# MLP up-projection: first half of the tokens run for two weight blocks before the second half, with an extra right-side weight pool

A Trainium2 kernel in Tile, reviewed for correctness before it was run.

## The reference

~~~python
import functools
import jax, jax.numpy as jnp
from jax import lax
import numpy as np
D_MODEL = 1024
BATCH = 1
SEQ = 1024
DEPTH = 2
DEC_BATCH = 8
DEC_SEQ = 16
PAST_LEN = 128
CHUNK = 64
N_LAYERS_A = DEPTH // 2
N_LAYERS_B = DEPTH - N_LAYERS_A
HEAD_DIM = 64
N_HEADS = D_MODEL // HEAD_DIM
N_KV_HEADS = 4
GROUP = N_HEADS // N_KV_HEADS
WINDOW_A = 128
LEFT_CHUNKS_A = WINDOW_A // CHUNK
LEFT_CHUNKS_B = 8
WINDOW_B = LEFT_CHUNKS_B * CHUNK
MAX_REL = 128
N_REL = 2 * MAX_REL + 1
D_FF = 4 * D_MODEL
EPS = 1e-6
NEG = -1e30
kernel_name = "yoco_chunk_stream_encoder_step"
def rmsnorm(x, g):
    xf = x.astype(jnp.float32)
    y = xf * lax.rsqrt(jnp.mean(xf * xf, axis=-1, keepdims=True) + EPS)
    return (y * g.astype(jnp.float32)).astype(x.dtype)
def band_mask(q_pos, k_pos, left_chunks):
    qc = q_pos[:, None] // CHUNK
    kc = k_pos[None, :] // CHUNK
    return (k_pos[None, :] >= 0) & (kc <= qc) & (kc >= qc - left_chunks)
def alibi_bias(q_pos, k_pos, slopes):
    dist = jnp.abs(q_pos[:, None] - k_pos[None, :]).astype(jnp.float32)
    bias = -slopes[:, None, None] * dist[None]
    return jnp.where(band_mask(q_pos, k_pos, LEFT_CHUNKS_A)[None], bias, NEG)
def relpos_bias(q_pos, k_pos, table):
    rel = jnp.clip(q_pos[:, None] - k_pos[None, :], -MAX_REL, MAX_REL) + MAX_REL
    bias = table.astype(jnp.float32)[:, rel]
    return jnp.where(band_mask(q_pos, k_pos, LEFT_CHUNKS_B)[None], bias, NEG)
def attend(q, k, v, bias, sink):
    b, tq = q.shape[:2]
    qg = q.reshape(b, tq, N_KV_HEADS, GROUP, HEAD_DIM)
    s = jnp.einsum('bqhgd,bkhd->bhgqk', qg, k).astype(jnp.float32) * (HEAD_DIM ** -0.5)
    s = s + bias.reshape(N_KV_HEADS, GROUP, tq, -1)
    if sink is None:
        p = jax.nn.softmax(s, axis=-1)
    else:
        sk = sink.astype(jnp.float32).reshape(N_KV_HEADS, GROUP, 1, 1)
        m = jnp.maximum(jnp.max(s, axis=-1, keepdims=True), sk)
        e = jnp.exp(s - m)
        p = e / (jnp.sum(e, axis=-1, keepdims=True) + jnp.exp(sk - m))
    o = jnp.einsum('bhgqk,bkhd->bqhgd', p.astype(v.dtype), v)
    return o.reshape(b, tq, N_HEADS * HEAD_DIM)
def band_attention_prompt(q, k, v, left_chunks, bias_fn, sink):
    b, s = q.shape[:2]
    n_chunks = s // CHUNK
    pad = left_chunks * CHUNK
    band = pad + CHUNK
    k_pad = jnp.pad(k, ((0, 0), (pad, 0), (0, 0), (0, 0)))
    v_pad = jnp.pad(v, ((0, 0), (pad, 0), (0, 0), (0, 0)))
    q_chunks = q.reshape(b, n_chunks, CHUNK, N_HEADS, HEAD_DIM).swapaxes(0, 1)
    def one_chunk(args):
        c, q_c = args
        start = c * CHUNK
        k_c = lax.dynamic_slice_in_dim(k_pad, start, band, axis=1)
        v_c = lax.dynamic_slice_in_dim(v_pad, start, band, axis=1)
        q_pos = start + jnp.arange(CHUNK)
        k_pos = start - pad + jnp.arange(band)
        return attend(q_c, k_c, v_c, bias_fn(q_pos, k_pos), sink)
    out = lax.map(one_chunk, (jnp.arange(n_chunks), q_chunks))
    return out.swapaxes(0, 1).reshape(b, s, N_HEADS * HEAD_DIM)
def project_a(x, g_norm, w_qkv, g_q, g_k):
    b, t = x.shape[:2]
    qkv = rmsnorm(x, g_norm) @ w_qkv
    q, k, v = jnp.split(qkv, [N_HEADS * HEAD_DIM, (N_HEADS + N_KV_HEADS) * HEAD_DIM], axis=-1)
    q = rmsnorm(q.reshape(b, t, N_HEADS, HEAD_DIM), g_q)
    k = rmsnorm(k.reshape(b, t, N_KV_HEADS, HEAD_DIM), g_k)
    return q, k, v.reshape(b, t, N_KV_HEADS, HEAD_DIM)
def project_q_b(x, g_norm, w_q, g_q):
    b, t = x.shape[:2]
    return rmsnorm((rmsnorm(x, g_norm) @ w_q).reshape(b, t, N_HEADS, HEAD_DIM), g_q)
def shared_kv(x, g_norm, w_kv, g_k):
    b, t = x.shape[:2]
    kv = (rmsnorm(x, g_norm) @ w_kv).reshape(b, t, 2, N_KV_HEADS, HEAD_DIM)
    return rmsnorm(kv[:, :, 0], g_k), kv[:, :, 1]
def mlp(x, g_norm, w_up, w_down):
    return jnp.square(jax.nn.relu(rmsnorm(x, g_norm) @ w_up)) @ w_down
def setup_inputs(seed: int = 0) -> dict:
    key = jax.random.key(seed)
    ks = jax.random.split(key, 24)
    nrm = lambda k, shape, scale: jax.random.normal(k, shape, jnp.float32) * scale
    len_a = min(WINDOW_A, PAST_LEN)
    len_b = min(WINDOW_B, PAST_LEN)
    qkv_w = (N_HEADS + 2 * N_KV_HEADS) * HEAD_DIM
    return {
        "x_prompt": nrm(ks[0], (BATCH, SEQ, D_MODEL), 1.0),
        "x_sample": nrm(ks[1], (DEC_BATCH, DEC_SEQ, D_MODEL), 1.0),
        "cache_k_a": nrm(ks[2], (N_LAYERS_A, DEC_BATCH, len_a, N_KV_HEADS, HEAD_DIM), 1.0),
        "cache_v_a": nrm(ks[3], (N_LAYERS_A, DEC_BATCH, len_a, N_KV_HEADS, HEAD_DIM), 1.0),
        "cache_k_b": nrm(ks[4], (DEC_BATCH, len_b, N_KV_HEADS, HEAD_DIM), 1.0),
        "cache_v_b": nrm(ks[5], (DEC_BATCH, len_b, N_KV_HEADS, HEAD_DIM), 1.0),
        "g_attn": 1.0 + nrm(ks[6], (DEPTH, D_MODEL), 0.05),
        "g_mlp": 1.0 + nrm(ks[7], (DEPTH, D_MODEL), 0.05),
        "w_qkv_a": nrm(ks[8], (N_LAYERS_A, D_MODEL, qkv_w), D_MODEL ** -0.5),
        "g_q_a": 1.0 + nrm(ks[9], (N_LAYERS_A, HEAD_DIM), 0.05),
        "g_k_a": 1.0 + nrm(ks[10], (N_LAYERS_A, HEAD_DIM), 0.05),
        "sink_a": nrm(ks[11], (N_LAYERS_A, N_HEADS), 0.5),
        "w_o_a": nrm(ks[12], (N_LAYERS_A, N_HEADS * HEAD_DIM, D_MODEL), (N_HEADS * HEAD_DIM) ** -0.5),
        "g_kv": 1.0 + nrm(ks[13], (D_MODEL,), 0.05),
        "w_kv": nrm(ks[14], (D_MODEL, 2 * N_KV_HEADS * HEAD_DIM), D_MODEL ** -0.5),
        "g_k_b": 1.0 + nrm(ks[15], (HEAD_DIM,), 0.05),
        "w_q_b": nrm(ks[16], (N_LAYERS_B, D_MODEL, N_HEADS * HEAD_DIM), D_MODEL ** -0.5),
        "g_q_b": 1.0 + nrm(ks[17], (N_LAYERS_B, HEAD_DIM), 0.05),
        "rel_bias_b": nrm(ks[18], (N_LAYERS_B, N_HEADS, N_REL), 0.5),
        "w_o_b": nrm(ks[19], (N_LAYERS_B, N_HEADS * HEAD_DIM, D_MODEL), (N_HEADS * HEAD_DIM) ** -0.5),
        "w_up": nrm(ks[20], (DEPTH, D_MODEL, D_FF), D_MODEL ** -0.5),
        "w_down": nrm(ks[21], (DEPTH, D_FF, D_MODEL), D_FF ** -0.5),
    }
def reference(x_prompt, x_sample, cache_k_a, cache_v_a, cache_k_b, cache_v_b,
              g_attn, g_mlp, w_qkv_a, g_q_a, g_k_a, sink_a, w_o_a,
              g_kv, w_kv, g_k_b, w_q_b, g_q_b, rel_bias_b, w_o_b, w_up, w_down):
    slopes = 2.0 ** (-8.0 * jnp.arange(1, N_HEADS + 1, dtype=jnp.float32) / N_HEADS)
    hp, hs = x_prompt, x_sample
    seq = x_prompt.shape[1]
    t_new = x_sample.shape[1]
    pos_s = PAST_LEN + jnp.arange(t_new)
    len_a = cache_k_a.shape[2]
    len_b = cache_k_b.shape[1]
    kpos_a = jnp.concatenate([PAST_LEN - len_a + jnp.arange(len_a), pos_s])
    kpos_b = jnp.concatenate([PAST_LEN - len_b + jnp.arange(len_b), pos_s])
    keep_a = min(WINDOW_A, seq)
    keep_b = min(WINDOW_B, seq)
    alibi_fn = functools.partial(alibi_bias, slopes=slopes)
    ka_p, va_p, ka_s, va_s = [], [], [], []
    for layer in range(DEPTH):
        if layer < N_LAYERS_A:
            i = layer
            qp, kp, vp = project_a(hp, g_attn[layer], w_qkv_a[i], g_q_a[i], g_k_a[i])
            ap = band_attention_prompt(qp, kp, vp, LEFT_CHUNKS_A, alibi_fn, sink_a[i])
            ka_p.append(kp[:, seq - keep_a:])
            va_p.append(vp[:, seq - keep_a:])
            qs, ks_, vs_ = project_a(hs, g_attn[layer], w_qkv_a[i], g_q_a[i], g_k_a[i])
            k_all = jnp.concatenate([cache_k_a[i], ks_], axis=1)
            v_all = jnp.concatenate([cache_v_a[i], vs_], axis=1)
            as_ = attend(qs, k_all, v_all, alibi_bias(pos_s, kpos_a, slopes), sink_a[i])
            ka_s.append(ks_)
            va_s.append(vs_)
            hp = hp + ap @ w_o_a[i]
            hs = hs + as_ @ w_o_a[i]
        else:
            j = layer - N_LAYERS_A
            if j == 0:
                kb_p, vb_p = shared_kv(hp, g_kv, w_kv, g_k_b)
                kb_s, vb_s = shared_kv(hs, g_kv, w_kv, g_k_b)
                kb_all = jnp.concatenate([cache_k_b, kb_s], axis=1)
                vb_all = jnp.concatenate([cache_v_b, vb_s], axis=1)
            rel_fn = functools.partial(relpos_bias, table=rel_bias_b[j])
            qp = project_q_b(hp, g_attn[layer], w_q_b[j], g_q_b[j])
            ap = band_attention_prompt(qp, kb_p, vb_p, LEFT_CHUNKS_B, rel_fn, None)
            qs = project_q_b(hs, g_attn[layer], w_q_b[j], g_q_b[j])
            as_ = attend(qs, kb_all, vb_all, relpos_bias(pos_s, kpos_b, rel_bias_b[j]), None)
            hp = hp + ap @ w_o_b[j]
            hs = hs + as_ @ w_o_b[j]
        hp = hp + mlp(hp, g_mlp[layer], w_up[layer], w_down[layer])
        hs = hs + mlp(hs, g_mlp[layer], w_up[layer], w_down[layer])
    new_k_a_prompt = jnp.stack(ka_p)
    new_v_a_prompt = jnp.stack(va_p)
    new_k_a_sample = jnp.stack(ka_s)
    new_v_a_sample = jnp.stack(va_s)
    new_k_b_prompt = kb_p[:, seq - keep_b:]
    new_v_b_prompt = vb_p[:, seq - keep_b:]
    return (hp, hs, new_k_a_prompt, new_v_a_prompt, new_k_b_prompt, new_v_b_prompt,
            new_k_a_sample, new_v_a_sample, kb_s, vb_s)
_drawn_inputs = setup_inputs
def setup_inputs(seed=0):
    import zlib
    import numpy as np
    out = dict(_drawn_inputs(seed))
    spreads = {}
    factors = {'g_q_a': 4.268, 'g_q_b': 8.0, 'sink_a': 7.199}
    for name, (base, spread) in spreads.items():
        noise = np.random.default_rng([zlib.crc32(name.encode()), seed]).standard_normal(out[name].shape)
        drawn = base * np.exp(spread * noise) if base else spread * noise
        out[name] = __import__('jax').numpy.asarray(drawn.astype(out[name].dtype))
    for name, factor in factors.items():
        out[name] = (out[name] * factor).astype(out[name].dtype)
    return out
~~~

## The kernel before

This version passed the check below.

Parts that the change does not touch are left out, as marked.

~~~python
from contextlib import ExitStack, nullcontext
import numpy as np
import concourse.bass as bass
import concourse.tile as tile
from concourse import mybir
F32 = mybir.dt.float32
F32R = mybir.dt.float32r
AF = mybir.ActivationFunctionType
ALU = mybir.AluOpType
AX = mybir.AxisListType
PE = mybir.EngineType.PE
P = 128
D = 1024
KC = D // P
NT = 8
ST = NT
NTILE = NT + 1
H = 16
KV = 4
G = 4
HD = 64
FF = 4096
FB = 256
NFB = FF // FB
SIDE = (0, 1, 6, 2, 3, 4, 5)
HB = 11
RORDER = (0, 1, 5, 2, 3, 6, 4)
EPS = 1e-6
BIG = 1e30
NREL = 257
SLOPES = [float(np.float32(2.0) ** np.float32(-8.0 * h / H)) for h in range(1, H + 1)]
C_BA = 0
C_SA = 256
C_SL2 = 544
C_SLS = 560
C_OH = 564
C_W = 568
def shape_constants():
# ... lines 39 to 47 left out
    for hh in range(4):
        for b in range(2):
            r = slice(b * 64 + hh * 16, b * 64 + hh * 16 + 16)
            sa[r, b * P : (b + 1) * P] = P + i[:, None] - np.arange(P)[None, :]
            sa[r, 256 + b * 16 : 256 + b * 16 + 16] = np.abs(i[:, None] - i[None, :])
# ... lines 53 to 60 left out
class Build:
# ... lines 62 to 66 left out
    def psum(self, role, shape, name):
        pool, tag = self.roles[role]
        return pool.tile(shape, F32, tag=tag, name=name)
    def psum_pools(self, st, name, banks, roles):
        pools = {}
        for tag, (bufs, _) in banks.items():
            pools[tag] = st.enter_context(
                self.tc.tile_pool(
                    name=f"ps_{name}_{tag}", bufs=bufs, space=bass.MemoryType.PSUM,
                    reuse_waits="tile",
                )
            )
        self.roles = {r: (pools[t], t) for r, t in roles.items()}
    def pool(self, st, name, bufs=1, side=None):
        return st.enter_context(
            self.tc.tile_pool(name=name, bufs=bufs, side=side, reuse_waits="tile")
        )
    def pad(self, st, name, n, side=None):
        self.pool(st, name, side=side).tile([P, n], F32, tag="pad", name="pad")
# ... lines 86 to 95 left out
    def raw(self, shape):
        self.nraw += 1
        pool, tag = self.raws[self.nraw % len(self.raws)]
        return pool.tile(shape, F32, tag=tag, name=tag, bufs=2)
    def load_block(self, dst, w, n0, g, ks=range(0, KC, 2), first=False):
        nc = self.nc
        wr = w.rearrange("(k p) n -> p k n", p=P)
# ... lines 103 to 118 left out
    def wo_proj(self, ps, oh, ol, w, nn, ks=range(4)):
        nc = self.nc
        for k in ks:
            nc.tensor.matmul(ps, oh[:, k, :], w[:, 0, k, nn], start=(k == 0), stop=False)
            nc.tensor.matmul(ps, oh[:, k, :], w[:, 1, k, nn], start=False, stop=False)
            nc.tensor.matmul(ps, ol[:, k, :], w[:, 0, k, nn], start=False, stop=(k == 3))
    def split_g(self, hi, lo, raw, g, k0, first=False):
        nc = self.nc
        for k in range(raw.shape[1]):
# ... lines 128 to 135 left out
    def wslot(self, kc=KC, n=512):
        self.nw += 1
        return self.wa[(self.nw + 1) % 2].tile([P, 2, kc, n], F32R, tag="w", name="w")
    def stats(self, small, junk, x, t):
        nc = self.nc
        ssq = small.tile([P, 1], F32, tag="xssq", name="xssq")
# ... lines 142 to 151 left out
    def proj(self, ps, ah, al, w, ks=range(KC)):
        nc = self.nc
        for k in ks:
            a, b = ah[k // 4][:, k % 4, :], al[k // 4][:, k % 4, :]
            nc.tensor.matmul(ps, a, w[:, 0, k, :], start=(k == 0), stop=False)
            nc.tensor.matmul(ps, a, w[:, 1, k, :], start=False, stop=False)
            nc.tensor.matmul(ps, b, w[:, 0, k, :], start=False, stop=(k == KC - 1))
    def q_stage1(self, work, small, ps, t, nb, fold):
        nc = self.nc
        ps3 = ps.rearrange("p (h d) -> p h d", d=HD)
        qn = self.scratch([P, 8, HD], F32, "qn")
        qr = work.tile([P, 8, HD], F32, tag="qr", name="qr", bufs=self.qrb)
        nc.scalar.activation(qn, ps3, AF.Square)
        nc.scalar.copy(qr, ps3)
        ssq = small.tile([P, 8], F32, tag="qssq", name="qssq")
        nc.vector.tensor_reduce(ssq, qn, AX.X, ALU.add)
        ms = small.tile([P, 8], F32, tag="qms", name="qms")
# ... lines 169 to 174 left out
        rs = small.tile([P, 8], F32, tag="qrs", name="qrs")
# ... lines 176 to 178 left out
    def q_stage2(self, qpool, qr, t):
        pt = self.transpose_pairs(qr, 4)
        qT = qpool.tile([P, 2, G, P], F32R, tag="qT", name="qT", bufs=2)
# ... lines 182 to 197 left out
    def stack(self, src, even, odd):
        a, b = slice(0, 64), slice(64, 128)
        self.split(even[a], even[b], src[a])
        self.split(odd[b], odd[a], src[b])
    def kv_stage1(self, work, small, ps, t, gk, gq8, gkq8, vst, kout, vout):
        nc = self.nc
        ps3 = ps[:, 0:256].rearrange("p (h d) -> p h d", d=HD)
        kw = work.tile([P, 2, KV, HD], F32, tag="kw", name="kw")
# ... lines 206 to 217 left out
        ssq = small.tile([P, KV], F32, tag="kssq", name="kssq")
        nc.vector.tensor_reduce(ssq, kn, AX.X, ALU.add)
        ms = small.tile([P, KV], F32, tag="kms", name="kms")
        nc.vector.tensor_scalar(ms, ssq, self.ex[:, t : t + 1], 1.0 / HD, ALU.add, ALU.mult)
        rs = small.tile([P, KV], F32, tag="krs", name="krs")
# ... lines 223 to 230 left out
    def k_stack(self, work, kn, gq8):
        nc = self.nc
        ks = work.tile([P, KV, HD], F32, tag="ks", name="ks")
        nc.vector.tensor_tensor(ks, kn, gq8.unsqueeze(1).to_broadcast([P, KV, HD]), ALU.mult)
        return ks
    def k_transpose(self, ks, dst):
        a, b = slice(0, 64), slice(64, 128)
        pt = self.transpose_pairs(ks, 2)
        even, odd = dst[0][:, 0::2], dst[0][:, 1::2]
# ... lines 240 to 249 left out
    def p_split(self, apool, get):
# ... lines 251 to 254 left out
        pth = apool.tile([P, G * P], F32R, tag="pth", name="pth")
        ptl = apool.tile([P, G * P], F32R, tag="ptl", name="ptl")
        self.split(pth, ptl, pt.rearrange("p h q -> p (h q)"))
        return pth, ptl
    def pv_mm(self, pv, v, pts, first, last):
        self.nc.tensor.matmul(pv, v, pts[0], start=first, stop=False)
        self.nc.tensor.matmul(pv, v, pts[1], start=False, stop=last)
    def load_halves(self, layer, half, t, a, b, e=None):
        nc = self.nc
# ... lines 264 to 269 left out
    def pv_store(self, apool, pv, dst, j):
        nc = self.nc
        t = apool.tile([P, 512], F32, tag="pvt", name="pvt", bufs=2)
# ... lines 273 to 278 left out
    def pv_out(self, apool, pv, oT, j):
        nc = self.nc
        t = apool.tile([64, 2, 2, P], F32, tag="pvt", name="pvt", bufs=1)
# ... lines 282 to 290 left out
    def score_a(self, apool, small, t, j, qT, probs):
        nc = self.nc
        t0 = max(0, t - 1)
        W = (t - t0 + 1) * P
        bias = self.cst[:, C_BA + 256 - W : C_BA + 256]
        mn = small.tile([P, G], F32, tag="mn", name="mn")
        l = small.tile([P, G], F32, tag="l", name="l")
        p = apool.tile([P, G, 256], F32, tag="p", name="p", bufs=self.pb)
# ... lines 299 to 325 left out
    def sink_norm(self, small, nm, sink, l, n):
        nc = self.nc
        sd = small.tile([P, G], F32, tag="sd", name="sd")[:, :n]
        nc.vector.tensor_tensor(sd, nm, sink, ALU.add)
        se = small.tile([P, G], F32, tag="se", name="se")[:, :n]
        nc.scalar.activation(se, sd, AF.Exp)
        nc.vector.tensor_tensor(l, l, se, ALU.add)
        li = small.tile([P, G], F32, tag="li", name="li")[:, :n]
        self.mark = nc.vector.reciprocal(li, l)
        return li
    def score_b(self, apool, small, t, j, qT, probs):
# ... lines 337 to 342 left out
        l = small.tile([P, G, 2], F32, tag="l", name="l")
        li = small.tile([P, G], F32, tag="li", name="li")
# ... lines 345 to 350 left out
        for i2 in range(0, G, 2):
# ... lines 352 to 363 left out
            mn = small.tile([P, 2, 2], F32, tag="mnb", name="mnb")
# ... lines 365 to 376 left out
            for i in range(2):
                h = i2 + i
                p = apool.tile([P, 640], F32, tag="p", name="p", bufs=self.pb)
# ... lines 380 to 387 left out
                )
                ps.append(p)
            h2 = slice(i2, i2 + 2)
            if far:
                nc.vector.tensor_tensor(l[:, h2, 1], l[:, h2, 1], l[:, h2, 0], ALU.add)
# ... lines 393 to 399 left out
    def score_w(self, apool, small, t, j, qT, probs):
# ... lines 401 to 404 left out
        W = nk * P
        ps = []
        l = small.tile([P, G], F32, tag="l", name="l")
        li = small.tile([P, G], F32, tag="li", name="li")
        for i2 in range(0, G, 2):
# ... lines 410 to 416 left out
            mn = small.tile([P, 2, 2], F32, tag="mnb", name="mnb")
# ... lines 418 to 427 left out
            for i in range(2):
                h = i2 + i
                p = apool.tile([P, 640], F32, tag="p", name="p", bufs=self.pb)
# ... lines 431 to 433 left out
                )
                ps.append(p)
            h2 = slice(i2, i2 + 2)
            nc.vector.reciprocal(li[:, h2], l[:, h2])
            for h in range(i2, i2 + 2):
# ... lines 439 to 448 left out
    def unit(self, up, small, layer, bp, j, v8, gq8, cache_k, cache_v):
        nc = self.nc
        kc = up.tile([P, 2, HD], F32, tag="kc", name="kc")
        nc.sync.dma_start(kc, cache_k[2 * bp : 2 * bp + 2, :, j, :].rearrange("b k d -> k b d"))
        vc = up.tile([P, 2, P], F32R, tag="vc", name="vc")
        vh, vl = vc[:, :, 0:HD], vc[:, :, HD:P]
        vr = up.tile([P, 2, HD], F32, tag="vr", name="vr")
        nc.sync.dma_start(vr, cache_v[2 * bp : 2 * bp + 2, :, j, :].rearrange("b k d -> k b d"))
        qu = up.tile([P, 2, P], F32R, tag="qu", name="qu")
# ... lines 458 to 461 left out
        kb = up.tile([P, 288], F32R, tag="kb", name="kb")
# ... lines 463 to 467 left out
        else:
            bias = up.tile([P, 288], F32, tag="ub", name="ub")
# ... lines 470 to 473 left out
        if "p" in self.engs:
            yield
            a, b = slice(0, 64), slice(64, 128)
            pt = self.psum("u", [P, P], "ps_utr")
            nc.tensor.transpose(pt, kp.rearrange("p b d -> p (b d)"), self.ident)
            self.split(kb[a, 0:P], kb[b, 0:P], pt[a])
            self.split(kb[b, P : 2 * P], kb[a, P : 2 * P], pt[b])
        else:
            ks = up.tile([P, 2, P], F32R, tag="uks", name="uks")
# ... lines 483 to 488 left out
            for b in range(2):
                nc.tensor.matmul(pt[:, b, :], ks[:, b, :], self.identr, start=True, stop=True)
            nc.scalar.copy(kb[:, 0:256], pt.rearrange("p b k -> p (b k)"))
        yield
# ... lines 493 to 495 left out
        mn = small.tile([P, 1], F32, tag="smn", name="smn")
        pn = up.tile([P, P], F32, tag="pn", name="pn")
        nc.gpsimd.memset(pn, 0.0)
        p = up.tile([P, 288], F32, tag="sp", name="sp") if layer == 0 else bias
        l = small.tile([P, 1], F32, tag="sl", name="sl")
# ... lines 501 to 507 left out
        else:
            nc.vector.tensor_tensor_reduce(s, s, bias, 1.0, BIG, ALU.add, ALU.min, mn)
            nc.scalar.activation(p, s, AF.Exp, bias=mn, scale=-1.0, accum_out=l)
            li = small.tile([P, 1], F32, tag="sli", name="sli")
            self.mark = nc.vector.reciprocal(li, l)
        for b in range(2):
            r = slice(b * 64, b * 64 + 64)
            nc.scalar.activation(p[r, 0:P], p[r, b * P : b * P + P], AF.Copy, scale=li[r])
        nc.scalar.activation(pn[:, bp * 32 : bp * 32 + 32], p[:, 256:288], AF.Copy, scale=li)
# ... lines 517 to 520 left out
        pts = up.tile([P, 2, 2, P], F32R, tag="pts", name="pts")
# ... lines 522 to 524 left out
        nc.tensor.matmul(
            po, v8[:, j], pts[:, 1], start=True, stop=False, skip_group_check=True
        )
        for b in range(2):
            c = slice(b * 64, b * 64 + 64)
            nc.tensor.matmul(
                po[:, :, c], vc[:, b], pts[:, 0, :, c], start=False, stop=(b == 1),
                skip_group_check=True,
            )
        t = up.tile([64, 2, P], F32, tag="uot", name="uot")
        nc.scalar.copy(t, po[64:P])
        nc.vector.tensor_tensor(t, po[0:64], t, ALU.add)
        so = up.tile([P, 2, 32], F32, tag="so", name="so")
# ... lines 538 to 544 left out
    def load_gvec(self, pool, g, tag, mul=None):
        t = pool.tile([P, HD], F32, tag=tag, name=tag)
# ... lines 547 to 552 left out
    def norm(self, small, junk, x):
        nc = self.nc
        ssq = small.tile([P, 1], F32, tag="mssq", name="mssq")
        nc.scalar.activation(junk, x, AF.Square, accum_out=ssq)
        ms = small.tile([P, 1], F32, tag="mms", name="mms")
        nc.vector.tensor_scalar(ms, ssq, 1.0 / D, EPS, ALU.mult, ALU.add)
        rs = small.tile([P, 1], F32, tag="mrs", name="mrs")
        nc.gpsimd.tensor_tensor(rs, ms, self.mhalf[:, 0:1], ALU.pow)
        return nc.vector.scalar_tensor_tensor(x, x, rs, self.gb, ALU.mult, ALU.mult)
    def wo_phase(self, layer, sx, x8, wo):
        nc = self.nc
        with ExitStack() as st:
# ... lines 565 to 567 left out
            osp, xs = {}, {}
            lo, hi = slice(0, 512), slice(512, 1024)
            def O(t, z):
                if t in self.kept:
                    xs[t] = self.kept[t]
                    return
                if len(xs) % 5 < 2:
                    xs[t] = self.rawp.tile([P, D], F32, tag="raw", name="x")
                else:
                    xs[t] = work.tile([P, D], F32, tag="x", name="x", bufs=3)
# ... lines 578 to 582 left out
            def second():
                self.last = work.tile([P, 4, P], F32, tag="o2", name="o2")
                return self.last
            def load_o(t, z):
                o = work.tile([P, 4, P], F32, tag=f"o{z}", name="o")
                self.load_halves(layer, 1, t, o, second, nc.vector)
                oh = work.tile([P, 4, P], F32R, tag=f"oh{z}", name="oh")
                ol = work.tile([P, 4, P], F32R, tag=f"ol{z}", name="ol")
                self.split(oh, ol, o)
                osp[t] = oh, ol
            def M(t):
                x = xs[t]
                for n in range(2) if t not in self.wo_done else ():
                    nn = slice(n * 512, n * 512 + 512)
                    ps = self.psum("m", [P, 512], "ps_wo")
                    self.wo_proj(ps, *osp[t], wo, nn)
# ... lines 599 to 601 left out
                if t not in self.kept:
                    self.norm(small, work.tile([P, D], mybir.dt.bfloat16, tag="junk", name="junk"), x)
# ... lines 604 to 617 left out
            def T(i, src):
                c = slice(i * P, i * P + P)
                for p in (0, 1, 2, 3, 4, 5, 6):
                    turn(src[p], sx[p], c, slice(0, 4))
            order = WO_ORDER[layer]
            ready, pend = set(), []
# ... lines 624 to 627 left out
            for n, t in enumerate(order):
# ... lines 629 to 636 left out
                if t == ST:
                    def sample():
                        for h in range(2):
                            turn(xs[ST][:, h * 512 : h * 512 + 512], x8, slice(0, P), slice(4 * h, 4 * h + 4))
                    pend.append(sample)
                elif (t + 4) % NT in ready:
                    i = t % 4
# ... lines 644 to 652 left out
    def mm3(self, ps, ah, al, bh, bl, first, last):
        mm = self.nc.tensor.matmul
        a = mm(ps, ah, bh, start=first, stop=False, skip_group_check=True)
        mm(ps, ah, bl, start=False, stop=False, skip_group_check=True)
        return a, mm(ps, al, bh, start=False, stop=last, skip_group_check=True)
    def behind(self, a, b):
        self.tc.add_manual_dep(b.ins, a.ins.name, AFTER, reason="order")
# ... lines 660 to 663 left out
    def up_pools(self, st, layer):
        sx = [None] * 8
        for p in (6, 2, 3, 5, 7, 4, 1, 0):
            pool = self.pool(st, f"h{p}_{layer}", side="right")
            shape = [P, KC, P] if p == 7 else [P, 4, NT // 2 * P]
            sx[p] = [pool.tile(shape, F32R, tag=f"sx{v}", name="sx") for v in range(2)]
        qp = self.pool(st, f"uq{layer}", side="right")
        rp = self.pool(st, f"ur{layer}", side="right")
        return sx[:7], sx[7], (qp, rp)
    def up_raw(self, layer, pools, b):
        rp = pools[1]
        wu = self.ins["w_up"][layer].rearrange("(h k p) n -> h p k n", h=2, p=P)
        raw = []
        for h in range(2):
            r = rp.tile([P, 4, FB], F32, tag="r", name="ru", bufs=3)
            self.nc.sync.dma_start(r, wu[h, :, :, b * FB : (b + 1) * FB])
            raw.append(r)
        return raw
    def mlp_up(self, layer, sx, x8, rp, raw0):
        nc = self.nc
        tt = nc.vector.tensor_tensor
        with ExitStack() as st:
            self.psum_pools(
                st, f"up{layer}", dict(x=(2, 1), z=(2, 1), y=(2, 1), s=(1, 1), t=(1, 1)),
                dict(x="x", y="y", z="z", s="s", t="t"),
            )
            groups = [[f"t0{n}" for n in (1, 2, 0, 3)] + ["q00", "q01"], ["t11", "t12"], ["t10", "t13"], ["q10", "q11"]]
            home = {}
            for n, tags in enumerate(groups):
                wp = self.pool(st, f"uw{n}_{layer}")
                home.update((t, wp) for t in tags)
            hp = self.pool(st, f"uh{layer}")
            def weights(b):
                raw = self.up_raw(layer, rp, b) if b else raw0
                quad = []
                for h in range(2):
                    q = [
                        take(f"q{b % 2}{v}") if h else rp[0].tile([P, 4, FB], F32R, tag=f"q{v}", name="wq")
                        for v in range(2)
                    ]
                    self.split(q[0], q[1], raw[h])
                    quad.append(q)
                b11, b12 = raw[0][:, :, 0:P], raw[0][:, :, P:FB]
                b21, b22 = raw[1][:, :, 0:P], raw[1][:, :, P:FB]
                t = b11, b22, b12, b21
                tt(t[0], b12, b11, ALU.subtract)
                tt(t[2], b22, b12, ALU.subtract)
# ... lines 711 to 713 left out
                for n in (1, 2, 0, 3):
                    w = take(f"t{b % 2}{n}")
                    self.split(w[:, 0], w[:, 1], t[n])
                    ts[n] = w[:, 0], w[:, 1]
                q = lambda h, n: [quad[h][v][:, :, n * P : n * P + P] for v in range(2)]
                return quad, [q(0, 0), q(1, 0), q(1, 1), ts[3], ts[0], ts[1], ts[2]]
            def act(t, src):
                a = nc.scalar.activation(t, src, AF.Relu)
                nc.scalar.activation(t, t, AF.Square)
                return a
            def sample(quad):
                s8 = self.psum("s", [P, FB], "ps_s8")
                z = []
                for h in range(2):
                    for k in range(4):
                        kk = h * 4 + k
                        z.append(self.mm3(
                            s8, x8[0][:, kk], x8[1][:, kk], quad[h][0][:, k], quad[h][1][:, k],
                            kk == 0, kk == KC - 1,
                        ))
                self.follow(z[0][0], z[-1][1])
                h8 = hp.tile([P, FB], F32, tag="h8", name="h8")
                self.marks = [act(h8, s8)]
                return h8
            def turn(b, h8):
# ... lines 739 to 741 left out
                h8t = hp.tile([P, 2, 2, P], F32R, tag="h8t", name="h8t")
                self.split(h8t[:, 0], h8t[:, 1], t8)
                nc.gpsimd.dma_start(self.h8d[b], h8t.bitcast(F32))
            def tokens(blk, quad, ws, e, c, with_sample):
                w = c.stop - c.start
                v = [z[:, c] for z in e]
                def product(ps, p, first, last):
                    (wh, wl), (sh, sl) = ws[p], sx[SIDE[p]]
                    z = [
                        self.mm3(
# ... lines 752 to 757 left out
                X = self.psum("x", [P, 512], "ps_x")[:, 0:w]
                Y = self.psum("y", [P, 512], "ps_y")[:, 0:w]
                Z = self.psum("z", [P, 512], "ps_z")[:, 0:w]
                product(X, 0, True, True)
                nc.scalar.copy(v[0], X)
                product(Z, 1, True, True)
                tt(v[0], Z, v[0], ALU.add)
                act(v[0], v[0])
                product(X, 5, False, True)
                nc.scalar.copy(v[1], X)
                if with_sample:
                    h8 = sample(quad)
                product(X, 6, False, True)
                a = nc.scalar.copy(v[3], X)
                product(Y, 4, True, True)
                b = tt(v[3], Y, v[3], ALU.add)
                if with_sample:
                    self.marks += [a, b]
                act(v[3], v[3])
                product(X, 3, False, True)
                act(v[2], X)
                if with_sample:
                    turn(blk, h8)
                product(Y, 2, False, True)
                tt(v[1], Y, v[1], ALU.add)
                act(v[1], v[1])
            def wtile(tag):
                return home[tag].tile([P, 4, FB] if tag[0] == "q" else [P, 2, 4, P], F32R, tag=tag, name="w")
            new = {t: wtile(t) for tags in groups for t in tags}
            take = lambda tag: new.pop(tag) if tag in new else wtile(tag)
            self.pe = None
            for b in range(NFB):
                quad, ws = weights(b)
                e = [hp.tile([P, 512], F32, tag="h", name="hc", bufs=HB) for _ in range(4)]
                if b == 0:
                    tokens(b, quad, ws, e, slice(0, 256), False)
                    tokens(b, quad, ws, e, slice(256, 512), True)
                else:
                    tokens(b, quad, ws, e, slice(0, 512), True)
                s = [hp.tile([P, 512], F32, tag="h", name="hs", bufs=HB) for _ in range(3)]
                self.combos(*e, [s[0], s[1], e[2], s[2]])
                for p, z in enumerate((e[0], e[1], e[3], s[0], s[1], e[2], s[2])):
                    nc.gpsimd.dma_start(self.hd[b // 4][:, p, b % 4], z)
    def mlp_down(self, layer, out):
        nc = self.nc
        tt = nc.vector.tensor_tensor
        wd = self.ins["w_down"][layer].rearrange("(b h p) n -> h p b n", h=2, p=P)
        with ExitStack() as st:
            self.psum_pools(st, f"dn{layer}", dict(y=(4, 1), x=(4, 1)), dict(x="x", y="y"))
            kinds = dict(
                s=([P, 2, 4, 512], F32R), w=([P, 2, 4, 512], F32R), h=([P, 4, 2, 2, P], F32R),
                r=([P, 4, 512], F32), p=([P, 4, D], F32),
            )
            homes = {}
            def fresh(tag):
                shape, dt = kinds[tag[0]]
                return homes[tag].tile(shape, dt, tag=tag, name=tag)
            slots = {}
            def place(name, *tags, side=None):
                pool = self.pool(st, f"d{name}{layer}", side=side)
                for t in tags:
                    homes[t] = pool
                    slots[t] = fresh(t)
            def take(tag):
                return slots.pop(tag) if tag in slots else fresh(tag)
            for n, tags in enumerate((("p0",), ("w2",), ("s2",), ("r5", "r6"), ("h8",), ("s1",), ("w1",), ("s0",))):
                place(f"e{n}_", *tags, side="right")
            place("a", "w0", "r1")
            place("b", "r2")
# ... lines 827 to 830 left out
            for t in range(NT // 2, NT):
                xs[t] = xp.tile([P, D], F32, tag=f"x{t}", name="x")
            self.bias_tiles(xp)
            xp.tile([P, 504], F32, tag="pad", name="pad")
            place("g", "r0")
            yp = self.pool(st, f"dy{layer}")
            for t in (ST, 0, 1):
                xs[t] = yp.tile([P, D], F32, tag=f"x{t}", name="x")
            yp = self.pool(st, f"dz{layer}")
            for t in (2, 3):
                xs[t] = yp.tile([P, D], F32, tag=f"x{t}", name="x")
            self.pe = self.sp = None
            self.nr = 0
            def take_raw():
                self.nr += 1
                return take(f"r{RORDER[(self.nr - 1) % 7]}")
            N = [slice(0, 512), slice(512, 1024)]
            ns = NFB // 4
            count = 0
            for s in range(ns):
# ... lines 851 to 862 left out
                def load_s(p):
                    nonlocal count
                    z = take(f"s{count % 3}")
                    svs[p] = z, f"w{(count + (count >= 9) + (count >= 16)) % 3}"
                    count += 1
                    load(z[:, 1].bitcast(F32), self.hd[s][:, p])
                def wsplit(p, src):
                    w = take(svs[p][1])
                    self.cut = self.split(w[:, 0], w[:, 1], src)
                    return w[:, 0], w[:, 1]
# ... lines 873 to 881 left out
                def load_h():
                    h8 = take("h8")
                    for q in range(4):
                        load(h8[:, q].bitcast(F32), self.h8d[s * 4 + q])
# ... lines 886 to 903 left out
                def product(banks, w, sv, first, done):
                    for i in range(4):
                        c = slice(i * P, i * P + P)
                        z = [
                            self.mm3(
# ... lines 909 to 930 left out
                X = [bank("x") for _ in range(4)]
# ... lines 932 to 935 left out
                if s == 0:
                    self.behind(self.cut[0], self.marks[1])
                    self.behind(self.cut[1], self.marks[2])
                product(X, w, sv, True, lambda i: add(i, 0, X[i]))
                s1 = bank("y")
                sample(s1, w, 0, True, True)
                add(ST, 1, s1)
                add(ST, 0, s1)
                w = wsplit(1, b[1][0])
                sv = ssplit(1)
                s1 = bank("y")
                sample(s1, w, 1, True, True)
                add(ST, 0, s1)
                Z = [bank("y") for _ in range(4)]
                product(Z, w, sv, True, lambda i: add(i, 0, Z[i]))
                t1 = b[0][0]
                tt(t1, b[0][1], b[0][0], ALU.subtract)
# ... lines 953 to 955 left out
                sv = ssplit(4)
                product(X, w, sv, False, lambda i: add(i, 1, X[i]))
                load_s(3)
                w = wsplit(3, t1)
                sv = ssplit(3)
                s2 = bank("y")
                sample(s2, w, 0, True, True)
                add(ST, 1, s2)
                Y = [bank("y") for _ in range(4)]
                product(Y, w, sv, True, lambda i: add(i + 4, 1, Y[i]))
                t4 = b[1][0]
                tt(t4, b[1][0], t2, ALU.subtract)
# ... lines 968 to 970 left out
                def third(i):
                    add(i, 1, Y[i])
                    store(i)
                product(Y, w, sv, False, third)
                s3 = bank("y")
                sample(s3, w, 1, True, True)
                add(ST, 1, s3)
                store(ST)
# ... lines 979 to 983 left out
                sv = ssplit(5)
                product(X, w, sv, False, lambda i: add(i + 4, 1, X[i]))
                load_s(2)
                w = wsplit(2, t4)
                sv = ssplit(2)
                def fourth(i):
                    add(i + 4, 0, X[i])
                    store(i + 4)
                product(X, w, sv, False, fourth)
    def bias_tiles(self, pool):
        self.tb = pool.tile([H, NREL], F32, tag="tb", name="tb")
        self.fr = pool.tile([H, 384], F32, tag="fr", name="fr")
        self.big = pool.tile([P, KV, 288], F32, tag="big", name="big")
    def prep_bias(self, dp):
        nc = self.nc
        with ExitStack() as st:
# ... lines 1000 to 1005 left out
            fd = dp.tile([H, 384], F32, tag="fd", name="fd")
            nc.sync.dma_start(fd, fr)
            rd = dp.tile([H, P, 384], F32, tag="rd", name="rd")
            nc.sync.dma_start(rd, fd[0:H].unsqueeze(1).to_broadcast([H, P, 384]))
            ra = rd[0:H]
            def fsrc(h, off, n, nh, hs, w):
                return bass.AP(
                    tensor=ra.tensor, offset=ra.offset + h * P * 384 + 127 + off,
                    ap=[[383, n], [hs * P * 384, nh], [1, w]],
                )
            self.fsrc = fsrc
            nc.vector.memset(big, BIG)
            for h4 in range(G):
                for b in range(2):
                    r = slice(b * 64 + h4 * 16, b * 64 + h4 * 16 + 16)
                    nc.sync.dma_start(big[r, :, b * P : b * P + P], fsrc(h4, 0, 16, KV, G, P))
                    c = 256 + b * 16
                    nc.sync.dma_start(big[r, :, c : c + 16], fsrc(h4, P, 16, KV, G, 16))
            self.biasSd = dp.tile([KV, P, 288], F32, tag="biasSd", name="biasSd")
            nc.sync.dma_start(self.biasSd[0:KV].rearrange("j p c -> p j c"), big)
    def load_gains(self, pool):
        nc, I = self.nc, self.ins
        g = pool.tile([5 * KC, P], F32, tag="pvt", name="g", bufs=1)
# ... lines 1029 to 1047 left out
    def run(self):
        nc, tc = self.nc, self.tc
        I = self.ins
# ... lines 1051 to 1057 left out
        with ExitStack() as top:
            cp = self.pool(top, "const")
            self.pad(top, "edge", 104, "right")
            dp = top.enter_context(tc.tile_pool(name="dram", bufs=1, space=bass.MemoryType.DRAM))
            self.dp = dp
            def const(shape, name):
                return cp.tile(shape, F32, tag=name, name=name)
            eye = cp.tile([P, P], F32, tag="eye", name="eye")
            nc.sync.dma_start(eye, I["eye"])
            self.identr = cp.tile([P, P], F32R, tag="identr", name="identr")
# ... lines 1068 to 1076 left out
            def dram(shape, name):
                return dp.tile(shape, F32, tag=name, name=name)
# ... lines 1079 to 1087 left out
            self.hTd = [dram([P, 2, KC, P], f"hTd{t}") for t in range(NTILE)]
            self.hd = [dram([P, 7, 4, 512], f"hd{n}") for n in range(NFB // 4)]
            self.h8d = [dram([P, 2, 2, P], f"h8d{n}") for n in range(NFB)]
            self.qT8d = [[dram([P, 512], f"qT8d{l}_{j}") for j in range(KV)] for l in range(2)]
            self.o2 = [c["o2"] for c in CFG]
# ... lines 1093 to 1101 left out
            for layer in range(2):
                with ExitStack() as st:
# ... lines 1104 to 1108 left out
                    self.gb = keep.tile([P, D], F32, tag="gb", name="gb")
                    self.sums = lambda: [
                        keep.tile([P, 512], F32, tag=f"s{n}", name="s") for n in range(4)
# ... lines 1112 to 1114 left out
                    with ExitStack() as more:
                        self.wa.append(self.pool(more, f"wb{layer}"))
                        wo = self.attention(layer)
                    sx, x8, rp = self.up_pools(st, layer)
                    raw0 = self.up_raw(layer, rp, 0)
                    self.wo_phase(layer, sx, x8, wo)
                    low.close()
                    self.mlp_up(layer, sx, x8, rp, raw0)
                self.mlp_down(layer, y if layer else lambda t: self.xd[t])
    def sinks(self, ring):
        nc, I = self.nc, self.ins
        self.cst = ring.tile([P, C_W], F32, tag="cst", name="cst")
        nc.sync.dma_start(self.cst, I["consts"])
        self.sink = ring.tile([P, H], F32, tag="sink", name="sink")
        nc.sync.dma_start(self.sink, I["sink_a"][0].partition_broadcast(P))
        self.nsink = ring.tile([P, H], F32, tag="nsink", name="nsink")
        nc.vector.tensor_scalar(self.nsink, self.sink, -1.0, None, ALU.mult)
        self.ssink = ring.tile([P, KV], F32, tag="ssink", name="ssink")
# ... lines 1133 to 1138 left out
        self.snsink = ring.tile([P, KV], F32, tag="snsink", name="snsink")
        nc.vector.tensor_scalar(self.snsink, self.ssink, -1.0, None, ALU.mult)
    def attention(self, layer):
        nc, I = self.nc, self.ins
        A = layer == 0
# ... lines 1144 to 1158 left out
        with ExitStack() as st:
# ... lines 1160 to 1171 left out
            self.scratch = lambda s, d, n: work.tile(s, d, tag="scr", name=n, bufs=2)
# ... lines 1173 to 1180 left out
            self.KT = kvp.tile([P, NT, KV, 2, P], F32R, tag="KT", name="KT")
            self.VS = kvp.tile([P, NT, KV, P], F32R, tag="VS", name="VS")
            v8 = kvp.tile([P, KV, P], F32R, tag="v8", name="v8")
            hts, qTs, qss, kss, probs, oTs, xr = {}, {}, {}, {}, {}, {}, {}
            x_src = self.x_in if A else lambda t: self.xd[t]
            def X(t):
                if A and t == ST:
                    xr[t] = apool.tile([P, D], F32, tag="qT", name="x", bufs=2)
                elif A:
                    xr[t] = work.tile([P, D], F32, tag="x", name="x", bufs=2)
                elif t == ST:
                    nb = cfg["bias_bufs"]
                    x = ring.tile([P, G, 256], F32, tag="biasB", name="x", bufs=nb)
                    xr[t] = x.rearrange("p g k -> p (g k)")
                else:
                    xr[t] = self.rawp.tile([P, D], F32, tag="raw", name="x")
                nc.sync.dma_start(xr[t], x_src(t))
            def N(t, at="h"):
                x = xr.pop(t)
                if at == "h":
                    hh = hpool.tile([P, 2, 4, P], F32R, tag="hh", name="hh")
                    hl = hpool.tile([P, 2, 4, P], F32R, tag="hl", name="hl")
                    hh, hl = ([z[:, 0], z[:, 1]] for z in (hh, hl))
                elif at == "p" and A:
                    hh = apool.tile([P, 2, 4, P], F32R, tag="p", name="hh", bufs=cfg["p_bufs"])
                    hl = apool.tile([P, 2, 4, P], F32R, tag="p", name="hl", bufs=cfg["p_bufs"])
                    hh, hl = ([z[:, 0], z[:, 1]] for z in (hh, hl))
                elif at == "pt":
                    hh = [apool.tile([P, 4, P], F32R, tag="pth", name="hh") for _ in range(2)]
                    hl = [apool.tile([P, 4, P], F32R, tag="ptl", name="hl") for _ in range(2)]
                else:
                    n = cfg["p_bufs"]
                    hh = [apool.tile([P, 4, P], F32R, tag="p", name="hh", bufs=n) for _ in range(2)]
                    hl = [apool.tile([P, 4, P], F32R, tag="p", name="hl", bufs=n) for _ in range(2)]
                self.transpose_x(x, hh, hl)
                self.stats(small, self.scratch([P, D], mybir.dt.bfloat16, "junk"), x, t)
                self.token_scales(t, True)
                hts[t] = hh, hl
                if at == "h" and t:
                    spill(t)
            def spill(t):
                for z in range(2):
                    c = slice(4 * z, 4 * z + 4)
                    for v in range(2):
                        d = nc.sync.dma_start(self.hTd[t][:, v, c], hts[t][v][z].bitcast(F32))
                        if t in (0, 1, ST):
                            self.behind(self.gate, d)
            def R(t):
                hh = hpool.tile([P, 2, 4, P], F32R, tag="hh", name="hh")
                hl = hpool.tile([P, 2, 4, P], F32R, tag="hl", name="hl")
# ... lines 1231 to 1234 left out
            def chunks(t, w, done, role):
                ps = []
                def chunk(k):
                    if k == 0:
                        ps.append(self.psum(role, [P, 512], "ps_mm"))
                    self.proj(ps[0], *hts[t], w(), [k])
                    if k == KC - 1:
# ... lines 1242 to 1249 left out
            def K2(t):
                if t < NT:
                    self.k_transpose(kss.pop(t), [self.KT[:, t, :, v] for v in range(2)])
                else:
                    kt8 = self.rawp.tile([P, KV, P], F32R, tag="raw", name="kt8")
                    self.k_transpose(kss.pop(t), [kt8])
                    nc.sync.dma_start(self.kT8d[layer], kt8.bitcast(F32))
            def Q1(t, nb, role="m"):
                def done(ps):
                    qss[t] = self.q_stage1(work, small, ps, t, nb, A)
                return chunks(t, lambda: wq[nb], done, role)
            def Q2(t, nb):
                r = self.q_stage2(apool, qss.pop(t), t)
# ... lines 1263 to 1286 left out
            def O(g, pv):
# ... lines 1288 to 1291 left out
                if j % 2 == 0:
                    oTs[t] = work.tile([P, 4, P], F32, tag="oT", name="oT")
# ... lines 1294 to 1296 left out
            def V(g, fills=()):
# ... lines 1298 to 1306 left out
                for i, (get, *r) in enumerate(l):
                    if not cfg["sf"]:
                        pend.append((self.p_split(apool, get), *r))
                    for _ in range(-(-ns * i // n), -(-ns * (i + 1) // n)):
                        next(scores, None)
# ... lines 1312 to 1329 left out
            def WO(t, half):
# ... lines 1331 to 1333 left out
                if kind == 0:
                    oh = work.tile([P, 4, P], F32R, tag="ks", name="oh")
                    ol = work.tile([P, 4, P], F32R, tag="kw", name="ol")
                elif kind == 1:
                    oh = work.tile([P, 4, P], F32R, tag="qr", name="oh", bufs=self.qrb)
                    ol = work.tile([P, 4, P], F32R, tag="qr", name="ol", bufs=self.qrb)
                else:
                    oh = hpool.tile([P, 4, P], F32R, tag="hh", name="oh")
                    ol = hpool.tile([P, 4, P], F32R, tag="hl", name="ol")
                self.split(oh, ol, o, "pool" if "O" in self.engs else "act", "pool" if "o" in self.engs else "dve")
                home = cfg["xt"].get(("AB"[half], t))
                if home == "x":
                    xt = work.tile([P, D], F32, tag="x", name="xo", bufs=2)
                elif home in ("hh", "hl"):
                    xt = hpool.tile([P, D], F32, tag=home, name="xo")
                else:
                    xt = self.rawp.tile([P, D], F32, tag="raw", name="xo")
# ... lines 1351 to 1366 left out
            def bias_b(j):
                b = ring.tile([P, G, 256], F32, tag="biasB", name="biasB", bufs=cfg["bias_bufs"])
# ... lines 1369 to 1408 left out
            gkq8 = ring.tile([P, HD], F32, tag="gkq", name="gkq")
# ... lines 1410 to 1563 left out
TAIL = [
# ... lines 1565 to 1582 left out
WO_PRIO = 600
AFTER = mybir.DependencyInfo(mybir.DependencyClass.NoSync, mybir.DependencyReason.DATA)
EARLY = (300, 150, 110, 90)
WO_ORDER = [[0, 4, 1, 5, 2, 6, 3, 7, ST], [0, 4, 1, 5, 6, 2, 7, 3, ST]]
CFG = [
# ... lines 1588 to 1592 left out
TC_KW = dict(schedule_with_timeline_sim=True)
_INS = [
# ... lines 1595 to 1598 left out
_OUTS = [
# ... lines 1600 to 1610 left out
def kernel(**inputs):
# ... lines 1612 to 1618 left out
    for name, a in given.items():
        arrays[f"in_{name}"] = a
        ins[name] = nc.dram_tensor(
# ... lines 1622 to 1624 left out
    for i, (shape, dtype) in enumerate(_OUTS):
        dt = mybir.dt.from_np(np.dtype(dtype))
        outs.append(nc.dram_tensor(f"out_{i}", shape, dt, kind="ExternalOutput").ap())
# ... lines 1628 to 1632 left out
~~~

## The change

The first column half of the normalised activations is ready before the output-projection phase has finished the rest. The change therefore runs that half for the first two weight blocks, not only for block 0, and then returns to finish both, sample rows included. A small extra pool on the right holds block 1's first-half weight split, so that blocks 0 and 1 can keep their weights resident together. The remaining blocks run full width as before.

~~~diff
--- before.py
+++ after.py
@@ -23,8 +23,9 @@
 FB = 256
 NFB = FF // FB
 SIDE = (0, 1, 6, 2, 3, 4, 5)
 HB = 11
+EARLY_BLOCKS = 2
 RORDER = (0, 1, 5, 2, 3, 6, 4)
 EPS = 1e-6
 BIG = 1e30
 NREL = 257
@@ -692,14 +693,15 @@
             for n, tags in enumerate(groups):
                 wp = self.pool(st, f"uw{n}_{layer}")
                 home.update((t, wp) for t in tags)
             hp = self.pool(st, f"uh{layer}")
+            qe = self.pool(st, f"ue{layer}", side="right")
             def weights(b):
                 raw = self.up_raw(layer, rp, b) if b else raw0
                 quad = []
                 for h in range(2):
                     q = [
-                        take(f"q{b % 2}{v}") if h else rp[0].tile([P, 4, FB], F32R, tag=f"q{v}", name="wq")
+                        take(f"q{b % 2}{v}") if h else (qe if b == 1 else rp[0]).tile([P, 4, FB], F32R, tag=f"q{v}", name="wq")
                         for v in range(2)
                     ]
                     self.split(q[0], q[1], raw[h])
                     quad.append(q)
@@ -785,20 +787,30 @@
                 return home[tag].tile([P, 4, FB] if tag[0] == "q" else [P, 2, 4, P], F32R, tag=tag, name="w")
             new = {t: wtile(t) for tags in groups for t in tags}
             take = lambda tag: new.pop(tag) if tag in new else wtile(tag)
             self.pe = None
-            for b in range(NFB):
-                quad, ws = weights(b)
-                e = [hp.tile([P, 512], F32, tag="h", name="hc", bufs=HB) for _ in range(4)]
-                if b == 0:
-                    tokens(b, quad, ws, e, slice(0, 256), False)
-                    tokens(b, quad, ws, e, slice(256, 512), True)
-                else:
-                    tokens(b, quad, ws, e, slice(0, 512), True)
-                s = [hp.tile([P, 512], F32, tag="h", name="hs", bufs=HB) for _ in range(3)]
+            halves = [slice(0, 256), slice(256, 512)]
+            def htile(name):
+                return hp.tile([P, 512], F32, tag="h", name=name, bufs=HB)
+            def finish(b, e):
+                s = [htile("hs") for _ in range(3)]
                 self.combos(*e, [s[0], s[1], e[2], s[2]])
                 for p, z in enumerate((e[0], e[1], e[3], s[0], s[1], e[2], s[2])):
                     nc.gpsimd.dma_start(self.hd[b // 4][:, p, b % 4], z)
+            begun = []
+            for b in range(EARLY_BLOCKS):
+                quad, ws = weights(b)
+                e = [htile("hc") for _ in range(4)]
+                tokens(b, quad, ws, e, halves[0], False)
+                begun.append((b, quad, ws, e))
+            for b, quad, ws, e in begun:
+                tokens(b, quad, ws, e, halves[1], True)
+                finish(b, e)
+            for b in range(EARLY_BLOCKS, NFB):
+                quad, ws = weights(b)
+                e = [htile("hc") for _ in range(4)]
+                tokens(b, quad, ws, e, slice(0, 512), True)
+                finish(b, e)
     def mlp_down(self, layer, out):
         nc = self.nc
         tt = nc.vector.tensor_tensor
         wd = self.ins["w_down"][layer].rearrange("(b h p) n -> h p b n", h=2, p=P)
~~~

## The check

The check is the build for the chip, then a run in the instruction-level simulator with its race detector on. The run must end, and the outputs must be finite and agree with the reference within bounds. The ways it can end:

A. it passes
B. a data race: two accesses to the same memory (SBUF, PSUM or DRAM) that nothing orders, a PSUM bank conflict among them
C. a semaphore race: a wait that different increments can meet, or an increment or clear that is not ordered with a wait and can change what the wait sees
D. deadlock or hang: instructions wait on each other for ever, whether the build finds the cycle, the simulator stops, or the run times out
E. NaN or inf turns up in an output or on the way
F. wrong values: finite, but they differ from the reference by more than the check allows
G. a read of memory that was never written or still holds another tile's data, or an access out of bounds
H. the build refuses the kernel: no space, an operand or instruction that the hardware rules do not allow, or a check of the builder such as low-precision accumulation
I. the chip stops the program with an error

## The review, before the run

**SBUF space (first suspect).** The new pool holds tags `q0` and `q1`, each `[P, 4, FB]` in fp32: 4 KiB apiece, 8 KiB in all.
- Right side: seven pairs of `sx` take 112 KiB, `x8` 8, `uq` 8 and `ur` 12, so 140 KiB. With `ue` it is 148.
- Left side: the `uw` pools take 24+8+8+8 = 48 KiB. `uh` takes 11×2 + 1 + 2 = 25. That makes 73.
- The new total is 221 KiB plus constants and the edge pad.

The Trainium skill's SBUF page gives 224 KiB active and about 208 after descriptor scratch. The old version already held 213 KiB here, so this build clearly has more than 208.

`mlp_down` gives a better bound.
- Its right side is 120 KiB.
- Its left side is 24 (`w0`, `r1`) + 8 (`r2`) + 16 (`r3`, `r4`, presumably placed in omitted lines) + 25 (`xp`) + 8 (`r0`) + 12 + 8 = 101 KiB.
- The total is again 221 KiB over the same constants and pad, and that passed.

`xp` and `uh` both end 73 KiB above the base, so `ue` falls where `r0` later sits. `gb` and the four `sums` tiles would add 12 KiB, which even the old version could not have held, so `low.close()` must free them. The fit is tight but supported.

**Pool nesting.** `qe` is the last right-side pool opened and belongs to the inner `st`. It closes before `ur`, `uq` and `sx`, so stack order holds.

**Weights of two live blocks.**
- Block 0 uses `uq` `q0`/`q1`, `q00`/`q01` and `t0n`.
- Block 1 uses `qe` `q0`/`q1`, `q10`/`q11` and `t1n`.
- No single-buffer tag is shared. Without `qe`, block 1's half 0 would wait on `uq` slots held until block 0's half 1, which is ordered behind it: a true cycle. `(qe if b == 1 else rp[0])` removes it.
- Block 2 is written after both blocks finish in program order. It takes block 0's tags, whose last readers are earlier.

**Raw tiles.** `ur` has three slots. Block 0's two raw tiles are read only inside `weights(0)`. Block 1's second load waits for one of them, and nothing in `weights(0)` depends on block 1.

**`h` slots.** The early blocks hold 4 + 4 = 8, and `finish(0)` takes 3, giving exactly `HB` = 11. `finish(1)` takes three more, freed by block 0's combos and stores, none of which needs block 1's second half. Block 2's four bring the count to 18, needing seven releases, which are block 0's seven. With `HB` at 10 the third `hs` tile of `finish(0)` would need a block 0 or block 1 tile freed too early; 11 suffices.

**PSUM.** Tags `x`, `y`, `z` have two banks each, `s` and `t` one, eight in total. Each `tokens` call takes one of each of `x`, `y`, `z` and finishes with it before the next call needs a third. `X` restarts with `product(X, 0, True, True)` over the same width it later accumulates, so the written-bits are right at 256 columns.

**PE order.** The visible `follow` chain follows program order. Block 1's half 0 may wait for output-phase SBUF, but that phase reads nothing from `mlp_up`.

**Coverage.** Columns 0:256 and 256:512 of both early blocks are written before `combos` runs in `finish`. `sample` and `turn` run once per block, in the second half. `h8d[b]` and `hd[b // 4][:, p, b % 4]` keep their indices.

**Marks.** `mlp_down` reads `marks[1]` and `marks[2]`. Block 15 still sets them last through `with_sample`.

**Numerics and races.** Each element sees the same products in the same order. Tile orders every conflicting access here, including `r0` in `mlp_down` waiting for `qe`'s release.

**Least trust:** the 8 KiB pool filling the gap exactly, then the 11-slot count.

A 90%, B 1%, C 1%, D 3%, E 0.5%, F 1%, G 0.5%, H 3%, I 0%.

Forecast: A

## The result

The version passed the check.

## An earlier try

An earlier version of this change deadlocked:

~~~text
DeadlockException: Deadlock detected!
Tile wq_5963 (needed by I-5965, InstTensorCopy from kernel.py::90) is waiting for a slot of tag 'q0' of pool 'uq0' (bufs=1); all of that tag's slots are held by wq_5836.
Tile r0_9570 (needed by I-9571, InstDMACopy from kernel.py::865) is waiting for a slot of tag 'r0' (without tag= or offset=, a tile's tag is its name) of pool 'dg0' (bufs=1); all of that tag's slots are held by r0_9024.
Tile ru_6388 (needed by I-6389, InstDMACopy from kernel.py::680) is waiting for a slot of tag 'r' of pool 'ur0' (bufs=3); all of that tag's slots are held by ru_5959, ru_5961, ru_6386.
If the tiles on a line above must be live at the same time, raise bufs= for their tag or give some of them another tag.
  line 1639, in kernel: with tile.TileContext(nc, **TC_KW) as tc:
~~~

From that version to this one:

~~~diff
--- before.py
+++ after.py
@@ -688,24 +688,25 @@
                 st, f"up{layer}", dict(x=(2, 1), z=(2, 1), y=(2, 1), s=(1, 1), t=(1, 1)),
                 dict(x="x", y="y", z="z", s="s", t="t"),
             )
             groups = [[f"t0{n}" for n in (1, 2, 0, 3)] + ["q00", "q01"], ["t11", "t12"], ["t10", "t13"], ["q10", "q11"]]
             home = {}
             for n, tags in enumerate(groups):
                 wp = self.pool(st, f"uw{n}_{layer}")
                 home.update((t, wp) for t in tags)
             hp = self.pool(st, f"uh{layer}")
+            qe = self.pool(st, f"ue{layer}", side="right")
             def weights(b):
                 raw = self.up_raw(layer, rp, b) if b else raw0
                 quad = []
                 for h in range(2):
                     q = [
-                        take(f"q{b % 2}{v}") if h else rp[0].tile([P, 4, FB], F32R, tag=f"q{v}", name="wq")
+                        take(f"q{b % 2}{v}") if h else (qe if b == 1 else rp[0]).tile([P, 4, FB], F32R, tag=f"q{v}", name="wq")
                         for v in range(2)
                     ]
                     self.split(q[0], q[1], raw[h])
                     quad.append(q)
                 b11, b12 = raw[0][:, :, 0:P], raw[0][:, :, P:FB]
                 b21, b22 = raw[1][:, :, 0:P], raw[1][:, :, P:FB]
                 t = b11, b22, b12, b21
                 tt(t[0], b12, b11, ALU.subtract)
                 tt(t[2], b22, b12, ALU.subtract)
~~~

## Why

The riskiest place is the block 1 copy of `q0` and `q1`, and the earlier try decides it. That version differed in two places only: it had no `qe`, and both early blocks took these tags from `rp[0]`, with one slot each. It deadlocked, and this one passed.

The code order of that try, by counting:
- In the message, `ru_6388` is needed by I-6389, so a raw tile is followed by its load. `ru_5959` and `ru_5961` therefore fit one `up_raw` call. `wq_5963` comes next as `q0`, 5964 fits `q1`, and I-5965 is the first copy of the split.
- `wq_5836` was made earlier. For any block from 2 on, every reader of an older `q0` comes earlier in the code, so no such cycle could form. Only trip `b = 1` of the early loop fits, with block 0's tile as holder.
- In code order there are four steps: block 0's `q0` (the holder), block 0's first half, block 1's `q0` (the waiter), block 1's first half. Only after these does block 0's second half read the holder for the last time.

So the waiter needs a slot whose release lies behind it. Block 0's second half could not run ahead. `product(X, 0, True, True)` uses `ws[0]`, which is `q(0, 0)`, slices of the `q0` and `q1` tiles in question. Tiles of PSUM tag `x` are first written in code order, so block 1's first-half `X` must be written before block 0's second-half `X`. The message's other two lines fit as consequences. `ru_6388` waits while `ru_5959` and `ru_5961` still have block 1's blocked split ahead of them. `r0_9570` belongs to `mlp_down`.

The cure is `(qe if b == 1 else rp[0])`. Block 1 gets its own slots, and blocks 2 and later return to `rp[0]` only after both early blocks are finished in code order. The other weights already had separate tags for even and odd blocks (`take(f"q{b % 2}{v}")`, `take(f"t{b % 2}{n}")`). Raising `EARLY_BLOCKS` to 3 alone would bring the same cycle back: block 2 would want block 0's tags before block 0's second half (not run).

The `h` slots are next. Two early blocks hold 8, and `finish(0)` takes 3, which makes `HB = 11`. `finish(1)` needs 3 more and block 2 needs 4, in all 7, exactly block 0's 4 + 3. A third early block would hold 12 before any `finish` and could not fit (not run).

PSUM and values hold as follows:
- Each `tokens` call asks for one tile each of `x`, `y` and `z`, with two slots per tag. No PSUM tile is carried from the first half to the second.
- Each half starts its own group with `product(X, 0, True, True)`.
- `e` is carried in `begun`, and `finish` comes after `halves[1]`, so `combos` sees all 512 columns.
- `sample` and `turn` run once per block, under `with_sample`. If both early passes had `True`, the sample rows would be computed twice. If both had `False`, `h8d[0]` and `h8d[1]` would stay unwritten (neither run).

Space is settled by the build: the 8 KiB pool fitted. The evidence does not settle how much room is left, or which later tile shares those bytes. It also does not settle whether block 1's early half really overlaps the output projection, because no timing is shown.

## On a chip

The pass does not show that the reordering gains anything on a chip, nor does it replace a run there for correctness. The skill's TensorE page ties the array clock to recent activity and idle gaps, so the benefit of more early matmuls has to be measured; no chip run is shown.

## The review in hindsight

The forecast was right. The deciding step was under the weights of two live blocks: "Without `qe`, block 1's half 0 would wait on `uq` slots held until block 0's half 1, which is ordered behind it: a true cycle." The earlier try shows that cycle, at tag `q0` of pool `uq0`. The review also closed the neighbouring counts: the separate even and odd tags, the raw tiles and the 11 slots of `h`.

It could have named what keeps block 0's second half from running ahead. It spoke of order in general, where `ws[0]` and the first-write order of PSUM tag `x` give the exact tie.

One claim went further than the printed code. "With `HB` at 10 the third `hs` tile of `finish(0)` would need a block 0 or block 1 tile freed too early" depends on which inputs `combos` still needs when it writes its last sum, and that body is not printed. A slot might come free in time. The claim does not bear on the forecast, since 11 is enough for `finish(0)` without any release.

The reckoning that the pool sits where `r0` later lies was likewise built on assumed placements. Of that reckoning, the pass confirms only that the pool fits.

## What to carry to other kernels

When a loop is split so that several trips begin before any of them finishes, list every single-slot tag a trip holds from its first part to its last. Where something keeps a trip's last part from running ahead of a later trip's first part, each trip begun early needs its own slot; otherwise the later trip's first write waits for a release that comes after it in the code and cannot come sooner, as the earlier try's `q0` did. Then count the multi-slot tags at the peak: tiles held by all begun trips plus those the first finish needs.
